# A change to a kernel

A Trainium2 kernel in raw Bass. Each change is traced through the code before it is run; then its result is given, and at the end why.

## The inputs

From the reference program:

~~~python
D_MODEL = 1024
BATCH = 1
SEQ = 512
DEPTH = 1
LRU_WIDTH = D_MODEL * 5 // 4
LRU_HEADS = 10
LRU_HEAD_DIM = LRU_WIDTH // LRU_HEADS
LRU_C = 8.0
LRU_CONV = 4
POOL_WIDTH = D_MODEL
POOL_WINDOWS = (2, 4, 8, 16)
POOL_GROUPS = len(POOL_WINDOWS)
POOL_GROUP_DIM = POOL_WIDTH // POOL_GROUPS
N_BRANCHES = 2
IN_WIDTH = LRU_WIDTH + POOL_WIDTH + N_BRANCHES * D_MODEL
D_FF = D_MODEL * 11 // 4
FFN_CONV = 3
RMS_EPS = 1e-6
SSM_WIDTH = 512
SSM_GROUP = 16
SSM_GROUPS = SSM_WIDTH // SSM_GROUP
SSM_STATE = 64
ATT_HEADS = 8
ATT_HEAD_DIM = 64
ATT_WIDTH = ATT_HEADS * ATT_HEAD_DIM
KV_LATENT = 128
IDX_HEADS = 4
IDX_HEAD_DIM = 64
TOPK_MAX = 256
Q_BLOCK = 128
FFN_HIDDEN = ((-(-8 * D_MODEL // 3) + 255) // 256) * 256
IN_SIZES = (SSM_WIDTH, ATT_WIDTH, KV_LATENT, IDX_HEADS * IDX_HEAD_DIM, IDX_HEAD_DIM, IDX_HEADS, D_MODEL, D_MODEL)
D_IN = sum(IN_SIZES)
EPS = 1e-6
_drawn_inputs = setup_inputs
def setup_inputs(seed=0):
    out = dict(first_inputs(seed))
    for name, value in second_inputs(seed + 1).items():
        if name != "x":
            out[name + "_2"] = value
    return out
def setup_inputs(seed=0):
    import zlib
    import numpy as np
    out = dict(_drawn_inputs(seed))
    spreads = {}
    factors = {'b_gate': 8.0,
     'ba_f': 8.0,
     'bx_f': 8.0,
     'ba_b': 8.0,
     'bx_b': 8.0,
     'b_pool': 8.0,
     'conv_f_b': 7.528,
     'b_mod_2': 5.779,
     'norm1_g_2': 8.0,
     'ssm_a_re_2': 64.0,
     'ssm_a_im_2': 64.0,
     'ssm_log_dt_2': 64.0,
     'ssm_b_re_2': 64.0,
     'ssm_b_im_2': 64.0,
     'ssm_c_re_2': 64.0,
     'ssm_c_im_2': 64.0,
     'b_ssm_glu_2': 46.898,
     'kv_norm_g_2': 8.0,
     'idx_k_norm_g_2': 8.0,
     'norm2_g_2': 3.892}
    for name, (base, spread) in spreads.items():
        noise = np.random.default_rng([zlib.crc32(name.encode()), seed]).standard_normal(out[name].shape)
        drawn = base * np.exp(spread * noise) if base else spread * noise
        out[name] = jnp.asarray(drawn.astype(out[name].dtype))
    for name, factor in factors.items():
        out[name] = (out[name] * factor).astype(out[name].dtype)
    return out
~~~

## The kernel

This version passes the check below. Parts that the changes do not touch are left out, as marked.

~~~python
from contextlib import ExitStack
import numpy as np
import concourse.bass as bass
from concourse import mybir
F32 = mybir.dt.float32
F32R = mybir.dt.float32r
ALU = mybir.AluOpType
ACT = mybir.ActivationFunctionType
S = 512
UB = 8
# ... lines 11 to 20 stand in the diff
NBANK = 8
NSLOT = 76
VECS = [
# ... lines 24 to 34 left out
    NV += _c
SMALL = [("t0", 20), ("t1", 20), ("t2", 20), ("t3", 20), ("half8", 20), ("neg8", 20), ("mag", 16),
         ("pc", 144), ("ps", 144), ("dt", 16), ("ang", 16), ("kk", 16), ("rr", 16), ("lre", 16),
# ... lines 38 to 44 stand in the diff
    SOFF[_n] = _o
    _o += _c
NSML = _o
# ... lines 48 to 59 left out
NMB, NMC = 5, 10
SHIFT_UNITS = [*range(133, 137), *range(181, 185)]
def mod_home(u):
    return ("mb", u % NMB) if u < 24 else ("mc", (u - 24) % NMC)
# ... lines 64 to 69 left out
TAPS = 4
# ... lines 71 to 78 left out
class Book:
    def __init__(self):
        self.events, self.gone, self.home, self.before, self.real = {}, {}, {}, {}, False
    def note(self, name, event):
        if self.real:
            assert self.events[name] == event, name
        else:
            assert name not in self.events, name
            self.events[name] = event
# ... lines 88 to 90 left out
    def at(self, *name):
        return self.events[name] if self.real else self.events.get(name, (None, 0))
    def freed(self, *name):
        most = {}
        for b in self.before[name]:
            for sem, n in self.gone[b] if self.real else self.gone.get(b, ()):
                if n > most.get(id(sem), (sem, 0))[1]:
                    most[id(sem)] = (sem, n)
        return list(most.values())
class Sig:
    def __init__(self, book, sem, by=1):
        self.book, self.sem, self.by, self.n = book, sem, by, 0
    def tick(self, name=None, *freed):
        self.n += self.by
        if name:
            self.book.note(name, (self.sem, self.n))
        self.release(*freed)
        return self.sem, self.by
    def note(self, *name):
        self.book.note(name, (self.sem, self.n))
    def release(self, *freed):
        for f in freed:
            self.book.free(f, (self.sem, self.n))
    def now(self):
        return self.sem, self.n
class Eng:
    def __init__(self, eng):
        self.eng, self.seen = eng, {}
    def wait_ge(self, *events):
        for sem, value in events:
            if value > self.seen.get(id(sem), 0):
                self.seen[id(sem)] = value
                self.eng.wait_ge(sem, value)
class Counting:
    def done(self, *args, **kw):
        return self
    then_inc = wait_ge = matmul = transpose = activation = preload_act_table = dma_start = done
# ... lines 128 to 135 stand in the diff
            if b % UB == 0:
                out += self.ahead(b)
# ... lines 138 to 149 stand in the diff
            x_d, w_d, mod_d, vec_d, cst_d, edge_d)
# ... lines 151 to 156 stand in the diff
        def sig(name, by=1):
            s = Sig(book, top.enter_context(nc.semaphore(name)), by)
            self.sigs.append(s)
            return s
        self.sigs = []
        self.pe_done, self.act_done = sig("pe_done"), sig("act_done")
        self.dve_done, self.pool_done = sig("dve_done"), sig("pool_done")
        self.w_hi, self.w_neg = sig("w_hi"), sig("w_neg")
        self.w_lo = [sig(f"w_lo{i}", 16) for i in range(NLO)]
        self.raw_in = [sig(f"raw_in{i}", 16) for i in range(NRAW)]
# ... lines 167 to 179 left out
        def sb(name, shape, dt=F32):
            return top.enter_context(nc.sbuf_tensor(name, shape, dt))
# ... lines 182 to 190 left out
        self.raw = sb("raw", [128, NRAW, UB * 128])
        self.whi = sb("whi", [128, NHI, UB * 128], F32R)
        self.wlo = sb("wlo", [128, NLO, UB * 128], F32R)
# ... lines 194 to 198 left out
        self.made = {}
        self.bank = {}
    def vc(self, name, j=0, n=1):
        return self.vec[:, VOFF[name] + j:VOFF[name] + j + n]
    def sm(self, name, j=0, n=1):
        if name == "lamr":
            return self.lams[:, j:j + n]
        return self.sml[:, SOFF[name] + j:SOFF[name] + j + n]
    def place(self, i, n):
        if (i, n) not in self.made:
            self.made[i, n] = [self.nc.alloc_sbuf_tensor_at(
                f"pl_{k}{i}_{n}", [128, n * S], t, offset=self.base + 4 * S * i)[:, :]
                for k, t in (("f", F32), ("r", F32R))]
        return self.made[i, n]
    def sb(self, *name):
        return self.place(*self.book.home[name])[0]
    def sr(self, *name):
        return self.place(*self.book.home[name])[1]
    def powers(self):
# ... lines 218 to 223 stand in the diff
    def factor(self, n, t=0, cols=1):
        if n == 3:
            return self.sm("r2", t, cols)
        return self.sm("r", 4 * ROOTS.index(3 if n == "g" else n) + t, cols)
def layout(k):
    home, before = k.book.home, k.book.before
    free = [(i, None) for i in range(k.slots)]
    def put(name, i, n, old):
        assert name not in home, name
        home[name] = (i, n)
        before[name] = [o for o in dict.fromkeys(old) if o is not None]
    def take(*name):
        i, old = free.pop(0)
        put(name, i, 1, [old])
    def run(names, n, top=False):
        have = dict(free)
        i = next(i for i in sorted(have, reverse=top) if all(i + j in have for j in range(n)))
        free[:] = [f for f in free if not i <= f[0] < i + n]
        if len(names) == 1:
            put(names[0], i, n, [have[i + j] for j in range(n)])
        else:
            w = n // len(names)
            for j, name in enumerate(names):
                put(name, i + w * j, w, [have[i + w * j + q] for q in range(w)])
    def give(*name):
        i, n = home[name]
        free.extend((i + j, name) for j in range(n))
    def pair(*name):
        take(*name, "hi")
        take(*name, "lo")
    def give_pair(*name):
        give(*name, "hi")
        give(*name, "lo")
# ... lines 257 to 347 left out
        run([(n,)], w, top=True)
# ... lines 349 to 537 left out
    assert not [c for c in "dsgau" if next(steps[c], "end") != "end"]
# ... lines 539 to 543 left out
    for m in range(8):
        give_pair("mg2", m)
    rows(5)
    normed(5, "h5")
    for m in range(8):
# ... lines 549 to 562 stand in the diff
        take("xg", m)
    for m in range(8):
        squares(6, m)
    rows(6)
    take("row", 6)
def tensor_engine(k, T):
    at, sb, sr, sm, done = k.at, k.sb, k.sr, k.sm, k.pe_done
    queries = k.queries
    matmul, transpose = T.eng.matmul, T.eng.transpose
# ... lines 572 to 575 left out
    def take(*tile):
        i, old = free.pop(0)
        k.bank[tile] = i
        k.book.before[tile] = [old] if old else []
        T.wait_ge(*k.freed(*tile))
        return k.banks[i]
    def give(*tile):
        free.append((k.bank[tile], tile))
# ... lines 584 to 589 stand in the diff
            T.wait_ge(at("w_hi_part"), at("w_lo_part"))
        elif j == 0 or (u, j) == (0, UB // 2):
            T.wait_ge(at("w_hi", u), at("w_lo", u))
        T.wait_ge(at(pair, kk, "hi"))
        matmul(out, wh, sr(pair, kk, "hi"), start=start, stop=False)
        matmul(out, wl, sr(pair, kk, "hi"), start=False, stop=False)
        T.wait_ge(at(pair, kk, "lo"))
        mm = matmul(out, wh, sr(pair, kk, "lo"), start=False, stop=stop)
        if stop or j == UB - 1:
            mm.then_inc(*done.tick(tile if stop else None))
        if j == UB - 1:
            done.note("unit", u)
    def tile(w, m, ks, pair, norms=()):
        if (w, m) in ready:
            return
        out = take(w, m)
        for kk in ks:
            if norms and kk == ks[-1]:
                sums(norms, 0)
            block((w, m), kk, pair, out, kk == ks[0], kk == ks[-1])
        give(w, m)
    def first(tiles, pair, between={}):
        outs = []
        for kk in range(8):
# ... lines 614 to 622 left out
    def in_turn(tiles, pair, between, first=8):
        last = [(0, kk) for kk in range(first, 8)]
# ... lines 625 to 627 left out
        outs = {}
        for n, kk in order:
# ... lines 630 to 638 left out
    def sums(norms, m, first=0, last=7):
# ... lines 640 to 642 left out
        for i, n in enumerate(norms):
            T.wait_ge(at("sq", n, m) if m == last and n != 1 else at("sq_part", n, m))
            for t in range(4):
                c = 4 * i + t
                mm = matmul(b[:, c:c + 1], sb("sq", n, m)[:, 128 * t:128 * t + 128], k.ones[:, 0:1],
# ... lines 648 to 652 left out
    def sums_of(n, rows):
        b = take("sums", n)
        T.wait_ge(at("sq", n, 0))
        for t in range(4):
            mm = matmul(b[:, t:t + 1], sb("sq", n, 0)[0:rows, 128 * t:128 * t + 128],
# ... lines 658 to 660 left out
    def shift_cols(i):
        b = take("shift_cols", i)
        T.wait_ge(at("shift_sum", i))
        for n in range(4):
            mm = matmul(b[:, n:n + 1], sb("shift", i)[:, 128 * n:128 * n + 128], k.ones[:, 0:1],
# ... lines 666 to 668 left out
    def sums_once(*norms):
        b = take("sums", norms[0])
        for i, n in enumerate(norms):
            T.wait_ge(at("sq_part", n, 0))
            for t in range(4):
                mm = matmul(b[:, 4 * i + t:4 * i + t + 1], sb("sq", n, 0)[:, 128 * t:128 * t + 128],
# ... lines 675 to 689 left out
        for _ in range(n):
# ... lines 691 to 804 left out
                               sb("tt", q)[:, 128 * i + 32 * n:128 * i + 32 * n + 32],
# ... lines 806 to 823 left out
    def dsa():
# ... lines 825 to 893 left out
        for hp in range(4):
            yield from scores(hp)
            for hh in (2 * hp, 2 * hp + 1):
                for q in range(4):
                    b = take("p_turn", hh, q)
                    for t in range(q, 4):
                        T.wait_ge(at("p_part", hh, t))
                        mm = transpose(b[:, 128 * t:128 * t + 128],
# ... lines 902 to 907 left out
            for q in range(4):
                for h, hh in enumerate((2 * hp, 2 * hp + 1)):
                    T.wait_ge(at("pt", hh, q), at("vt", q))
                    mm = matmul(b[64 * h:64 * h + 64, 128 * q:S],
# ... lines 912 to 940 left out
    def glu():
        for m in range(8):
            bs = [take("w_ssm_glu_2", 8 + m), take("w_ssm_glu_2", m)]
# ... lines 944 to 953 left out
    for c in ORDER:
        next(steps[c], None)
    first([("w_out_2", m) for m in range(2)], "mg2")
    for m in range(2, 8):
        tile("w_out_2", m, range(8), "mg2")
    done.release(*[("mg2", i, h) for i in range(8) for h in ("hi", "lo")])
# ... lines 960 to 971 stand in the diff
        for i in range(2):
            t = 2 * h + i
            mm = matmul(b[:, i:i + 1], sb("sq", 6, 0)[:, 128 * t:128 * t + 128], k.ones[:, 0:1],
                        start=i == 0, stop=False)
        mm.then_inc(*done.tick(None, ("sq", 6, 0)))
    def sums_last(h):
        b = k.ps("sums", 6, h)
        T.wait_ge(at("sq", 6, 7, h))
        for i in range(2):
            t = 2 * h + i
            mm = matmul(b[:, i:i + 1], sb("sq", 6, 7)[:, 128 * t:128 * t + 128], k.ones[:, 0:1],
                        start=False, stop=i == 1)
        mm.then_inc(*done.tick(("sums", 6, h), ("sq", 6, 7)))
        give("sums", 6, h)
    def half_rows(h, copy=0):
        b = take("rows", 6, h, copy)
        T.wait_ge(at("inv_rms", 6, h))
        for i in range(2):
            mm = matmul(b[:, 128 * i:128 * i + 128],
                        k.factor(6, 2 * h + i).broadcast_to([128, 128]), k.ident, start=True, stop=True)
        mm.then_inc(*done.tick(("rows", 6, h, copy)))
        give("rows", 6, h, copy)
    def last_tile(between):
        begin = len(k.plan)
# ... lines 996 to 1003 stand in the diff
                        T.wait_ge(at("w_hi", u), at("w_lo", u))
# ... lines 1005 to 1011 stand in the diff
                    mm.then_inc(*done.tick(("last", h)))
# ... lines 1013 to 1020 stand in the diff
    half_rows(1)
    half_rows(1, 1)
    assert len(k.plan) == NBLK
def scalar_engine(k, A):
    at, sb, sr, ps, freed, vc, sm, done = k.at, k.sb, k.sr, k.ps, k.freed, k.vc, k.sm, k.act_done
    queries = k.queries
# ... lines 1027 to 1036 stand in the diff
            rounded_half(u)
            if u in BY_VECTOR:
                continue
            act(k.wlo[:, u % NLO, :], k.raw[:, u % NRAW, :], ACT.Copy, scale=-1.0).then_inc(
                *k.w_neg.tick(("w_neg", u)))
    def weights(n):
        rounded_weights(units.due(n))
    def square(n, m, src, made, scale=1.0, last=False):
        if last:
            A.eng.preload_act_table(ACT.Sqrt)
        A.wait_ge(at(*made), *freed("sq", n, m))
        act(sb("sq", n, m), src, ACT.Square, scale=scale).then_inc(*done.tick(("sq", n, m)))
# ... lines 1049 to 1052 left out
    def rounded(pair, m, src, made):
        A.wait_ge(at(*made), *freed(pair, m, "hi"))
        act(sr(pair, m, "hi"), src, ACT.Copy).then_inc(*done.tick((pair, m, "hi")))
    def factorless(pair, m, src, made, gain, *gained):
        A.wait_ge(at(*made), at(*gained), *freed(pair, m, "hi"))
        act(sr(pair, m, "hi"), src, ACT.Copy, scale=gain).then_inc(*done.tick((pair, m, "hi")))
    def normed(n, pair, shift=None, between={}):
# ... lines 1060 to 1065 left out
            act(sm("sh", 4 * i, 4), ps("shift_cols", i)[:, 0:4], ACT.Copy).then_inc(
                *done.tick(("shift_made", i), ("shift_cols", i)))
        for m in range(8):
            A.wait_ge(at("nf", n, m), *freed(pair, m, "hi"))
            act(sr(pair, m, "hi"), sb("nf", n, m), ACT.Identity if shift else ACT.Copy,
                **({"bias": shift(m)} if shift else {})).then_inc(*done.tick((pair, m, "hi")))
# ... lines 1072 to 1181 left out
        act(sb("cond", i), sb("cond", i), ACT.Silu).then_inc(*done.tick(("cond", i)))
# ... lines 1183 to 1219 left out
                    act(sb("stt")[32 * r:32 * r + 32, 128 * i + 32 * r:128 * i + 128],
                        ps("s5_taps", q)[32 * i:32 * i + 32, 0:128 - 32 * r], ACT.Copy).then_inc(
                        *done.tick(("tt_made", q) if (i, r) == (3, TAPS - 1) else None))
# ... lines 1223 to 1358 left out
            act(sb("side", m), ps("w_ssm_glu_2", 8 + m), ACT.Sigmoid,
                bias=vc("b_ssm_glu_2", 8 + m)).then_inc(
                *done.tick(("glu_gate", m), ("w_ssm_glu_2", 8 + m)))
# ... lines 1362 to 1383 left out
        square(5, m, sb("xz", m), ("x", 5, m))
# ... lines 1385 to 1390 left out
    for j in range(22):
        if j > 1:
            weights(8)
        if j == 1:
            rounded_weights(units.ahead())
        if j < 2:
            A.wait_ge(at("gate_2_scaled", j), at("shift_made", 1), *freed("f2", j))
            act(sb("f2", j), ps("w_ffn_gate_2", j), ACT.Silu, bias=sm("sh", 4 + 2 * j)).then_inc(
                *done.tick(("silu", j), ("w_ffn_gate_2", j)))
        else:
            A.wait_ge(at("w_ffn_gate_2", j), *freed("f2", j))
            act(sb("f2", j), ps("w_ffn_gate_2", j), ACT.Silu).then_inc(
# ... lines 1403 to 1417 stand in the diff
        A.wait_ge(at("x", 6, 7, h), *freed("sq", 6, 7))
        act(sb("sq", 6, 7)[:, cols], sb("xz", 7)[:, cols], ACT.Square).then_inc(
            *done.tick(("sq", 6, 7, h)))
# ... lines 1421 to 1424 left out
    act(sb("row", 6)[:, 256:512], ps("rows", 6, 1, 1)[:, 0:256], ACT.Copy).then_inc(
        *done.tick(("row", 6)))
    for m in (0, 7):
        A.wait_ge(at("x", 7, m, 1))
        A.eng.dma_start(k.out_d[m][:, 256:512], sb("xz", m)[:, 256:512]).then_inc(
            *k.y_out[1].tick(("y", m)))
def vector_engine(k, V):
    at, sb, sr, ps, freed, vc, sm, done = k.at, k.sb, k.sr, k.ps, k.freed, k.vc, k.sm, k.dve_done
    queries = k.queries
    tt, ts, stt = V.eng.tensor_tensor, V.eng.tensor_scalar, V.eng.scalar_tensor_tensor
    scan, copy, memset = V.eng.tensor_tensor_scan, V.eng.tensor_copy, V.eng.memset
    reciprocal = V.eng.reciprocal
    def add_square(n, m, last=7):
        if 0 < m <= last:
            V.wait_ge(at("sq", n, m), at("sq", n, 0), done.now())
            tt(sb("sq", n, 0), sb("sq", n, 0), sb("sq", n, m), ALU.add).then_inc(
                *done.tick(("sq_part", n, 0) if m == last else None, ("sq", n, m)))
    def square(n, m, x, made):
        V.wait_ge(at(*made), *freed("sq", n, m))
        tt(sb("sq", n, m), x, x, ALU.mult).then_inc(*done.tick(("sq", n, m)))
# ... lines 1445 to 1448 left out
    def rest(pair, m, src, *freed_by):
        V.wait_ge(at(pair, m, "hi"), *freed(pair, m, "lo"))
        tt(sr(pair, m, "lo"), src, sr(pair, m, "hi").bitcast(F32), ALU.subtract).then_inc(
            *done.tick((pair, m, "lo"), *freed_by))
# ... lines 1453 to 1456 left out
    def normed(n, pair, xname, made, gain, shift=None, between={}):
# ... lines 1458 to 1467 left out
                stt(sr(pair, m, "lo"), sb("nf", n, m), shift(m), sr(pair, m, "hi").bitcast(F32),
                    ALU.add, ALU.subtract).then_inc(*done.tick((pair, m, "lo"), ("nf", n, m)))
# ... lines 1470 to 1477 left out
            tt(sb("sq", 1, m), sb("sq", 1, m), sb("sq", 1, q), ALU.add).then_inc(
                *done.tick(("sq_part", 1, m) if q % 4 == 3 else None, ("sq", 1, q)))
# ... lines 1480 to 1518 left out
    for _, j in FIRST_IN:
# ... lines 1520 to 1595 left out
        f0, f1, f2 = (sb("pl", t)[:, 600 * q:600 * q + S + 16] for q in range(3))
# ... lines 1597 to 1644 left out
        dt, ang, kk, rr, lre, lim, den, ta, tb, cre, cim, mag = (
            sm(n, 0, 16) for n in ("dt", "ang", "kk", "rr", "lre", "lim", "den", "ta", "tb", "cre",
                                   "cim", "mag"))
# ... lines 1648 to 1741 left out
        down = [a[:, :, TAPS - 1::-1] for a in (lamr, lami)]
# ... lines 1743 to 1749 left out
        memset(sb("stt"), 0.0).then_inc(*done.tick(("taps_zero",)))
# ... lines 1751 to 1845 left out
    def mod_step(n=1):
        nonlocal steps
        for u in range(steps, steps + n):
# ... lines 1849 to 1851 left out
            last = 19 <= u < 24 or u >= 38
# ... lines 1853 to 1857 left out
    def mod_bias(first, n):
        V.wait_ge(at("mod_used", first + n - 1))
        tt(sm("mod", first, n), sm("mod", first, n), vc("b_mod_2", first, n), ALU.add).then_inc(
            *done.tick(("mod_cols", first)))
    def shift_part(i, part):
# ... lines 1863 to 1865 left out
        for q in range(8):
            col, raw = sm("mod", 24 * i + q), k.raw[:, u % NRAW, 128 * q:128 * q + 128]
# ... lines 1868 to 1891 left out
    def factorless_rest(m, pair="v2", xname="x", made=2, gain=None):
        V.wait_ge(at("x", made, m), at(pair, m, "hi"), *freed(pair, m, "lo"))
        stt(sr(pair, m, "lo"), sb(xname, m), vc("g_ffn", m) if gain is None else gain,
            sr(pair, m, "hi").bitcast(F32), ALU.mult, ALU.subtract).then_inc(
            *done.tick((pair, m, "lo")))
# ... lines 1897 to 1922 left out
        tt(g, g, sb("up", 22 + j), ALU.mult).then_inc(*done.tick(None, ("up", 22 + j)))
        halves("act1", j, g)
    def subtracted(u):
# ... lines 1926 to 1932 stand in the diff
        if j:
            glu_1(j - 1)
        up(22 + j)
        if j == 21:
            subtracted(BY_VECTOR[1])
        if 0 < j < 11:
            mod_step()
        if j == 11:
            mod_step(2)
            mod_bias(0, 24)
            V.wait_ge(at("mod_cols", 0))
# ... lines 1944 to 1950 left out
    units = Units(NLO, BY_VECTOR[2])
    units.blocks = BLK_DOWN
    def weights(n):
        for u in units.due(n):
            if u in BY_VECTOR:
                subtracted(u)
# ... lines 1957 to 2000 left out
    def s5():
        for step, q in PLACES:
# ... lines 2003 to 2005 left out
                re, im = ps("bu", 0, q), ps("bu", 1, q)
# ... lines 2007 to 2014 left out
            elif step == "c":
                for turned, z, last in (("turned_re", q1, "scan_re"), ("turned_im", q3, "scan_im")):
                    V.wait_ge(at(turned, q), at("mags_in"))
                    for i in range(4):
                        cols = slice(128 * i, 128 * i + 128)
# ... lines 2020 to 2137 left out
            f = sb("side", m)
# ... lines 2139 to 2148 left out
            stt(sb("side", m), ps("w_ssm_glu_2", m), vc("b_ssm_glu_2", m), sb("side", m), ALU.add,
                ALU.mult).then_inc(*done.tick(("glu_out", m), ("w_ssm_glu_2", m)))
# ... lines 2151 to 2161 left out
    def gated_add(col, m, w, old, new):
        V.wait_ge(at(w, m), at("x_back_2", m) if old == 4 else at("x", old, m))
        stt(sb("xz", m), ps(w, m), sm("mod", col + m), sb("xz", m), ALU.mult, ALU.add).then_inc(
            *done.tick(("x", new, m), (w, m)))
    mod_step(3)
    mod_bias(24, 16)
    V.wait_ge(at("mod_cols", 0), at("mod_cols", 24))
    stt(sm("gs2", 0, 8), sm("mod", 32, 8), 1.0, vc("norm2_g_2", 0, 8), ALU.add, ALU.mult).then_inc(
        *done.tick(("gain2",)))
    V.wait_ge(at("gain2"))
    for m in range(8):
        gated_add(16, m, "w_out_2", 4, 5)
        add_square(5, m)
        factorless_rest(m, "v5", "xz", 5, sm("gs2", m))
# ... lines 2176 to 2178 left out
    subtracted(185)
    def pair_scaled(j):
        V.wait_ge(at("row", 5))
        scaled(5, ("w_ffn_gate_2", j), ("gate_2_scaled", j), False)
# ... lines 2183 to 2191 stand in the diff
            stt(sb("f2", j), ps("w_ffn_up_2", j), sm("sh", 5 + 2 * j), sb("f2", j), ALU.add,
                ALU.mult).then_inc(*done.tick(("f2", j), ("w_ffn_up_2", j)))
# ... lines 2194 to 2218 stand in the diff
        reciprocal(r, r).then_inc(*done.tick(("inv_rms", 6, h)))
        for m in range(2 * h, 8):
            V.wait_ge(at("rows", 6, h, 0), at("x", 6, 7, h) if m == 7 else at("x", 6, m))
            if m < 2:
                V.wait_ge(at("xg", m))
            x = sb("xz", m)[:, cols]
            stt(x, x, vc("final_g_2", m), ps("rows", 6, h, 0)[:, 0:256], ALU.mult,
                ALU.mult).then_inc(*done.tick(("x", 7, m, h)))
def gpsimd_engine(k, P):
    at, sb, sr, freed, done = k.at, k.sb, k.sr, k.freed, k.pool_done
    tt = P.eng.tensor_tensor
    units = Units(NLO, 2)
    def halves(due):
        for u in due:
            if u in BY_VECTOR:
                continue
            P.wait_ge(at("w_neg", u))
            P.eng.dma_start(k.wlo[:, u % NLO, :].bitcast(F32), k.raw[:, u % NRAW, :],
                            accum_op=ALU.add).then_inc(*k.w_lo[u % NLO].tick(("w_lo", u)))
    def weights(n):
        halves(units.due(n))
# ... lines 2240 to 2281 left out
        for _ in range(6):
# ... lines 2283 to 2304 left out
    def glu():
        for m in range(8):
# ... lines 2307 to 2310 left out
            P.wait_ge(at("glu_out", m), at("sg", m))
            tt(sb("side", m), sb("side", m), sb("sg", m), ALU.mult).then_inc(
                *done.tick(("side", m), ("sg", m)))
            yield
    steps = {"d": dsa(), "s": s5(), "g": gates(), "a": att_proj(), "u": glu()}
    left = {"g": 64, "a": 16}
    for c in ORDER:
        if c in left:
            left[c] -= 1
        if left.get(c, 0) >= 0:
# ... lines 2321 to 2327 stand in the diff
        tt(sb("xz", m)[:, cols], sb("xg", m)[:, cols], sb("row", 6)[:, cols], ALU.mult).then_inc(
            *done.tick(("x", 7, m, 1)))
# ... lines 2330 to 2343 stand in the diff
    def normed():
        for u in units.ahead():
            load(u + NRAW)
        weights(32)
    def load_x(m):
        dma(sb("x0", m), k.x_d[m]).then_inc(*k.x_in[m].tick(("x0", m)))
    load_x(0)
    dma(k.raw[:, 0, 512:1024], k.w_d[0][:, 512:1024]).then_inc(*k.raw_in[0].tick(("raw", 0)))
# ... lines 2352 to 2358 left out
    dma(k.vec[:, 8:NV], k.vec_d[:, 8:NV]).then_inc(*k.vec_in.tick(("vec",)))
    dma(k.tri, k.cst_d[1]).then_inc(*k.tri_in.tick(("tri",)))
    for u in units.ahead():
        load(u + NRAW)
    dma(k.edge, k.edge_d).then_inc(*k.edge_in.tick(("edge",)))
# ... lines 2364 to 2374 left out
    def load_mod(n=1):
        nonlocal loads
        for u in range(loads, loads + n):
            last = u - (NMB if u < 24 else NMC)
# ... lines 2379 to 2381 left out
            dma(sb(*mod_home(u)), k.mod_d[u]).then_inc(*k.mod_in[i].tick(("mod", u)))
# ... lines 2383 to 2390 left out
                    sb("stt")[32 * j:32 * j + 32]).then_inc(
# ... lines 2392 to 2418 left out
        dma(sb("cond", i), k.cond_d).then_inc(*k.cond_in.tick(("cond_row", i)))
# ... lines 2420 to 2488 left out
        for _ in range(6):
# ... lines 2490 to 2513 left out
            dma(sb("xz", m), k.xs_d[m]).then_inc(*k.x_in[m].tick(("x_back_2", m)))
# ... lines 2515 to 2518 left out
    def load_gate(g):
        Q.wait_ge(at("gate_out", g), *freed("sg", g))
        dma(sb("sg", g), k.spill_d[g]).then_inc(*k.gate_io[g].tick(("sg", g)))
# ... lines 2522 to 2534 left out
    left = {"g": 64}
    for c in ORDER:
        if c in left:
            left[c] -= 1
        if left.get(c, 0) >= 0:
            next(parts[c], None)
    weights(64)
    normed()
    for j in range(22):
        if j > 1:
# ... lines 2545 to 2551 stand in the diff
    for m in (2, 3, 4, 5, 6, 1):
        Q.wait_ge(at("x", 7, m, 1))
        dma(k.out_d[m][:, 256:512], sb("xz", m)[:, 256:512]).then_inc(*k.y_out[0].tick(("y", m)))
    for g in range(16):
        Q.wait_ge(at("sg", g))
    for m in range(8):
        Q.wait_ge(at("x_back_2", m))
    Q.wait_ge(at("y", 1), at("y", 7))
# ... lines 2560 to 2566 left out
        k.uk = k.sb("uk").rearrange("p (c n) -> p c n", c=2)
# ... lines 2568 to 2579 left out
def lay_out(inputs, plan):
# ... lines 2581 to 2587 left out
    mats = {n: one[n] for n in ("w_in", "p_a", "p_b", "w_out", "w_up", "w_down", "w_ssm_glu_2",
# ... lines 2589 to 2611 left out
        elif name in ("g_final", "final_g_2"):
# ... lines 2613 to 2620 left out
    for g, wd in enumerate((2, 4, 8, 16)):
        lo = np.clip(t - wd // 2, 0, S - 1)
        hi = np.clip(t + wd // 2 - 1, 0, S - 1)
        share = (wd / (hi - lo + 1)).astype(np.float32)
        edge[:, g, 0, 0:wd // 2] = share[0:wd // 2]
        edge[:, g, 1, 8 - wd // 2:8] = share[S - wd // 2:S]
    ssm = np.zeros((128, 4, 16, 32), np.float32)
    for c, name in enumerate(("ssm_b_re_2", "ssm_b_im_2", "ssm_c_re_2", "ssm_c_im_2")):
        a = one[name] if c < 2 else one[name].transpose(0, 2, 1)
# ... lines 2630 to 2635 stand in the diff
    mod = one["w_mod_2"].T.reshape(48, 128, 1024)
# ... lines 2637 to 2647 stand in the diff
    spill = nc.dram_tensor("spill", (16, 128, S), F32, kind="Internal").ap()
    tab = nc.dram_tensor("tab", (4, 128, 7 * S), F32, kind="Internal").ap()
    xs = nc.dram_tensor("xs", (8, 128, S), F32, kind="Internal").ap()
    return build(nc, *aps, spill, tab, xs, out)
def kernel(**inputs):
# ... lines 2653 to 2655 left out
    plan = program(nc)
# ... lines 2657 to 2660 left out
~~~

## The check

Each version is built for the chip and then run in the instruction-level simulator with its race detector on. The run must end, and the outputs must be finite and agree with the reference within bounds. A version can fail by a data race, a semaphore race, a deadlock, NaN or inf, wrong values, a read of memory that it has not written, or a refusal by the build. The simulator fills memory that was never written with NaN and refuses most reads of bytes that still belong to an earlier tile. The race detector takes semaphore waits and drains, with what follows from them, as order. Queue order serves between TensorE's matmuls and transposes, except in the row-tile case below; on another engine it does not order a compute instruction's write after an earlier compute instruction's read, whatever the distance. It also counts as data races, when nothing orders them, two engines on one PSUM bank and 32-partition quadrant, reads included; two matmuls from different row tiles of one tiling mode into one bank and quadrant; and two Pool instructions in which different Q7 cores both read or both write the same 16 partitions, the cores being counted from each operand's start partition. A wait on an engine's compute instruction covers its earlier compute instructions. Most reads of SBUF or PSUM bytes last written under another tensor's name are refused, padding included.

## Change 1, to the kernel above

~~~diff
--- before.py
+++ after.py
@@ -11,10 +11,37 @@
 NRAW = 4
 NHI = 4
 NLO = 4
-NBLK = 1976
+NBLK = 1880
 NUNIT = NBLK // UB
-BY_VECTOR = [2, *range(114, 138), *range(140, 146), *range(169, 177), 185, *range(188, NUNIT)]
+NP = 6
+NPASS = 4
+SW = 128 * NP
+STR_AT = 207
+NRAWS = NUNIT + 4 * NPASS
+NHIS = NUNIT + 7 * NPASS
+BY_VECTOR = [2, *range(114, 138), *range(140, 146), *range(169, 177), 185, *range(188, NHIS)]
 BLK_DOWN = 888
+A11, A22, A12, A21 = range(4)
+COMBOS = [((A11,), "bz", 1, "b", 1), ((A22,), "bz", 0, "b", 0), ((A11, A12), "by", 1, "a", 1),
+          ((A11, A22), "bu", 0, "d", 0), ((A21, A22), "bx", 0, "c", 0), ((A12, A22), "by", 0, "a", 0),
+          ((A21, A11), "bx", 1, "c", 1)]
+TAKEN_FROM = (5, 6)
+BY_POOL = (3, 5, 6)
+SUM_HOME = {2: ("ssum", 0), 3: ("ssum", 1), 4: ("ssum", 2), 5: ("ssum", 1), 6: ("ssum", 0)}
+def hi_place(u):
+    return u if u < STR_AT else u + 7 * NPASS
+def raw_place(h):
+    if h < STR_AT:
+        return h
+    assert h >= STR_AT + 7 * NPASS
+    return h - 3 * NPASS
+def combo_of(h):
+    n = h - STR_AT
+    return divmod(n, 7) if 0 <= n < 7 * NPASS else None
+def combo_place(q, c):
+    return STR_AT + 7 * q + c
+def quarter_place(q, s):
+    return STR_AT + 4 * q + s
 EPS = 1e-6
 NEG = -3.0e38
 BIG = 1.0e30
@@ -38,7 +65,7 @@
          ("lim", 16), ("den", 16), ("ta", 16), ("tb", 16), ("cre", 16), ("cim", 16),
          ("mod", 48), ("gs1", 8), ("gs2", 8), ("r1", 4), ("r2", 4), ("r", 28), ("wi", 16), ("m8", 8),
          ("need", 1), ("nm", 16), ("rsm", 16), ("lami", 80), ("ckr", 64), ("cki", 64),
-         ("mag4", 16), ("sh", 8)]
+         ("mag4", 16), ("sh", 8), ("ngate", 8)]
 SOFF = {}
 _o = 0
 for _n, _c in SMALL:
@@ -128,8 +155,8 @@
     tensor_tensor = tensor_scalar = scalar_tensor_tensor = tensor_tensor_scan = tensor_copy = done
     reciprocal = memset = max = match_replace = tensor_tensor_reduce = done
 class Units:
-    def __init__(self, depth, made=0):
-        self.blocks, self.next, self.depth = 0, made, depth
+    def __init__(self, depth, made=0, count=NHIS):
+        self.blocks, self.next, self.depth, self.count = 0, made, depth, count
     def due(self, n):
         out = []
         for b in range(self.blocks, self.blocks + n):
@@ -138,12 +165,12 @@
         self.blocks += n
         return out
     def ahead(self, b=None):
-        last = min((self.blocks if b is None else b) // UB + self.depth, NUNIT)
+        last = min((self.blocks if b is None else b) // UB + self.depth, self.count)
         out = list(range(self.next, last))
         self.next = max(self.next, last)
         return out
 class Kit:
-    def __init__(self, nc, top, x_d, w_d, mod_d, cond_d, vec_d, cst_d, edge_d, ssm_d, uk_d, spill_d,
+    def __init__(self, nc, top, x_d, w_d, mod_d, cond_d, vec_d, cst_d, edge_d, ssm_d, uk_d, ws_d, spill_d,
                  tab_d, xs_d, out_d):
         self.nc = nc
         self.x_d, self.w_d, self.mod_d, self.vec_d, self.cst_d, self.edge_d = (
@@ -151,6 +178,7 @@
         self.cond_d, self.xs_d = cond_d, xs_d
         self.ssm_d, self.uk_d, self.spill_d, self.tab_d, self.out_d = (
             ssm_d, uk_d, spill_d, tab_d, out_d)
+        self.ws_d = ws_d
         self.plan = []
         self.book = book = Book()
         self.at, self.freed = book.at, book.freed
@@ -218,6 +246,12 @@
         return self.sb("scp")[:, 0:1280].rearrange("p (c k i n) -> p c k i n", c=2, k=5, i=4)
     def ps(self, *name):
         return self.banks[self.bank[name]]
+    def combined(self, c):
+        return self.sb(*SUM_HOME[c])[:, 0:SW]
+    def moving(self, tile, half, p, part):
+        if tile == "bu":
+            return self.sr("bu", p)[:, 256 * (part == "lo"):256 * (part == "lo") + 256]
+        return self.sr(tile, p, part)[:, 256 * half:256 * half + 256]
     def queries(self, *name, t):
         i, c = ((1, 384), (2, 0), (1, 0), (0, 0))[t]
         return self.sb(*name, i)[:, c:c + 128 * (t + 1)]
@@ -549,14 +583,37 @@
         give_pair("v5", m)
     give("row", 5)
     give("shift", 1)
+    for u in range(38, 40):
+        give(*mod_home(u))
+    for i in range(3):
+        run([("ssum", i)], 2)
     for j in range(22):
         take("f2", j)
-        pair("act2", j)
-        give("f2", j)
-        if j == 11:
-            for i in range(NMC):
-                give("mc", i)
-            give("cond", 1)
+        if j >= 2 * NP:
+            pair("act2", j)
+            give("f2", j)
+        elif j % 2:
+            p = j // 2
+            for i in range(2):
+                take("bs", p, i)
+            for n in ("bx", "bz", "by"):
+                pair(n, p)
+            take("bu", p)
+            give("f2", j - 1)
+            give("f2", j)
+            for i in range(2):
+                give("bs", p, i)
+        if 1 <= j < 9:
+            give(*mod_home(39 + j))
+            if j == 8:
+                give("cond", 1)
+        if j == 2 * NP:
+            for p in range(NP):
+                for n in ("bx", "bz", "by"):
+                    give_pair(n, p)
+                give("bu", p)
+            for i in range(3):
+                give("ssum", i)
     for m in range(8):
         give_pair("h5", m)
     for m in range(2):
@@ -584,6 +641,7 @@
     def block(tile, kk, pair, out, start, stop):
         u, j = divmod(len(k.plan), UB)
         k.plan.append((tile[0], kk, tile[1]))
+        u = hi_place(u)
         c = slice(128 * j, 128 * j + 128)
         wh, wl = k.whi[:, u % NHI, c], k.wlo[:, u % NLO, c]
         if u == 0 and j == 0:
@@ -960,12 +1018,38 @@
     in_turn(FIRST_FFN_2, "v5", {(1, 2): [lambda: sums_once(5)],
                                 (1, 6): [lambda: to_rows(5), lambda: shift_cols(1)]}, first=7)
     done.release(*[("v5", m, h) for m in range(8) for h in ("hi", "lo")])
+    def seven_products(q):
+        outs = {}
+        for c, (_, moving, half, bank, side) in enumerate(COMBOS):
+            h = combo_place(q, c)
+            if bank not in outs:
+                outs[bank] = take("seven", q, bank)
+            out = outs[bank][:, 256 * side:256 * side + 256]
+            T.wait_ge(at("w_hi", h), at("w_lo", h))
+            for p in range(NP):
+                w = slice(128 * p, 128 * p + 128)
+                wh, wl = k.whi[:, h % NHI, w], k.wlo[:, h % NLO, w]
+                T.wait_ge(at(moving, p, "hi"))
+                matmul(out, wh, k.moving(moving, half, p, "hi"), start=p == 0, stop=False)
+                matmul(out, wl, k.moving(moving, half, p, "hi"), start=False, stop=False)
+                T.wait_ge(at(moving, p, "lo"))
+                mm = matmul(out, wh, k.moving(moving, half, p, "lo"), start=False, stop=p == NP - 1)
+            mm.then_inc(*done.tick(("seven", q, c)))
+            done.note("unit", h)
+        for bank in outs:
+            give("seven", q, bank)
     for j in range(22):
         tile("w_ffn_gate_2", j, range(8), "h5")
         tile("w_ffn_up_2", j, range(8), "h5")
+        if j == 2 * NP:
+            assert len(k.plan) == STR_AT * UB
+            for q in range(NPASS):
+                seven_products(q)
+            done.release(*[(n, p, h) for n in ("bx", "by", "bz") for p in range(NP) for h in ("hi", "lo")],
+                         *[("bu", p) for p in range(NP)])
     done.release(*[("h5", i, h) for i in range(8) for h in ("hi", "lo")])
     for m in range(7):
-        tile("w_ffn_down_2", m, range(22), "act2")
+        tile("w_ffn_down_2", m, range(2 * NP, 22), "act2")
     def sums_others(h):
         b = take("sums", 6, h)
         T.wait_ge(at("sq_part", 6, 0))
@@ -996,8 +1080,9 @@
         for h in range(2):
             cols = slice(256 * h, 256 * h + 256)
             out = take("last", h)
-            for kk in range(22):
-                u, j = divmod(begin + kk, UB)
+            for kk in range(2 * NP, 22):
+                u, j = divmod(begin + kk - 2 * NP, UB)
+                u = hi_place(u)
                 if h == 0:
                     k.plan.append(("w_ffn_down_2", kk, 7))
                     if j == 0:
@@ -1005,7 +1090,7 @@
                 c = slice(128 * j, 128 * j + 128)
                 wh, wl = k.whi[:, u % NHI, c], k.wlo[:, u % NLO, c]
                 hi, lo = sr("act2", kk, "hi")[:, cols], sr("act2", kk, "lo")[:, cols]
-                matmul(out[:, 0:256], wh, hi, start=kk == 0, stop=False)
+                matmul(out[:, 0:256], wh, hi, start=kk == 2 * NP, stop=False)
                 matmul(out[:, 0:256], wl, hi, start=False, stop=False)
                 mm = matmul(out[:, 0:256], wh, lo, start=False, stop=kk == 21)
                 if kk == 21:
@@ -1013,8 +1098,8 @@
                     give("last", h)
                 for step in between.get((h, kk), ()):
                     step()
-    last_tile({(0, 15): [lambda: sums_others(0), lambda: sums_others(1)],
-               (1, 4): [lambda: sums_last(0)], (1, 7): [lambda: half_rows(0)]})
+    last_tile({(1, 14): [lambda: sums_others(0), lambda: sums_others(1)],
+               (1, 16): [lambda: sums_last(0)], (1, 19): [lambda: half_rows(0)]})
     keep_warm(480)
     sums_last(1)
     keep_warm(128)
@@ -1027,10 +1112,23 @@
     act = A.eng.activation
     units = Units(NHI, NHI)
     def rounded_half(u):
-        A.wait_ge(at("raw", u))
+        if combo_of(u):
+            q, c = combo_of(u)
+            if c < 2:
+                r = quarter_place(q, COMBOS[c][0][0])
+                A.wait_ge(at("raw", r))
+                src = k.raw[:, r % NRAW, 0:SW]
+            else:
+                A.wait_ge(at("ssum", q, c))
+                src = k.combined(c)
+            A.wait_ge(at("unit", u - NHI))
+            act(k.whi[:, u % NHI, 0:SW], src, ACT.Copy).then_inc(*k.w_hi.tick(("w_hi", u)))
+            return
+        r = raw_place(u)
+        A.wait_ge(at("raw", r))
         if u >= NHI:
             A.wait_ge(at("unit", u - NHI))
-        act(k.whi[:, u % NHI, :], k.raw[:, u % NRAW, :], ACT.Copy).then_inc(
+        act(k.whi[:, u % NHI, :], k.raw[:, r % NRAW, :], ACT.Copy).then_inc(
             *k.w_hi.tick(("w_hi", u)))
     def rounded_weights(due):
         for u in due:
@@ -1403,15 +1501,26 @@
                 *done.tick(("silu", j), ("w_ffn_gate_2", j)))
         if j > 1:
             weights(8)
-        rounded("act2", j, sb("f2", j), ("f2", j))
+        if j >= 2 * NP:
+            rounded("act2", j, sb("f2", j), ("f2", j))
+        elif j % 2:
+            p = j // 2
+            rounded("bz", p, sb("bs", p, 0), ("bs", p, 0))
+            A.wait_ge(at("bs", p, 1), *freed("bu", p))
+            act(sr("bu", p)[:, 0:256], sb("bs", p, 1)[:, 0:256], ACT.Copy).then_inc(
+                *done.tick(("bu", p, "hi")))
+            rounded("bx", p, sb("f2", j - 1), ("f2_summed", j - 1))
+            rounded("by", p, sb("f2", j), ("f2_summed", j))
+        if j == 2 * NP:
+            weights(8 * 7 * NPASS)
     for m in range(7):
-        weights(22)
+        weights(22 - 2 * NP)
         square(6, m, sb("xz", m), ("x", 6, m))
         if m < 2:
             A.wait_ge(*freed("xg", m))
             act(sb("xg", m), sb("xz", m), ACT.Copy, scale=vc("final_g_2", m)).then_inc(
                 *done.tick(("xg", m)))
-    weights(22)
+    weights(22 - 2 * NP)
     A.eng.preload_act_table(ACT.Sqrt)
     for h in range(2):
         cols = slice(256 * h, 256 * h + 256)
@@ -1926,7 +2035,15 @@
         V.wait_ge(at("w_hi", u))
         if u - NLO not in BY_VECTOR:
             V.wait_ge(at("unit", u - NLO))
-        tt(k.wlo[:, u % NLO, :], k.raw[:, u % NRAW, :], k.whi[:, u % NHI, :].bitcast(F32),
+        if combo_of(u):
+            q, c = combo_of(u)
+            r = quarter_place(q, COMBOS[c][0][0])
+            src = k.raw[:, r % NRAW, 0:SW] if c < 2 else k.combined(c)
+            tt(k.wlo[:, u % NLO, 0:SW], src, k.whi[:, u % NHI, 0:SW].bitcast(F32),
+               ALU.subtract).then_inc(*done.tick(("w_lo", u), *[SUM_HOME[c]] if c > 1 else []))
+            return
+        r = raw_place(u)
+        tt(k.wlo[:, u % NLO, :], k.raw[:, r % NRAW, :], k.whi[:, u % NHI, :].bitcast(F32),
            ALU.subtract).then_inc(*done.tick(("w_lo", u)))
     for j in range(22):
         up(j)
@@ -2183,9 +2300,73 @@
         scaled(5, ("w_ffn_up_2", j), ("up_2_scaled", j), j == 1)
     normed(5, "h5", "xz", ("x", 5), lambda m: sm("gs2", m), lambda m: sm("mod", 24 + m),
            {4: lambda: pair_scaled(0), 7: lambda: pair_scaled(1)})
+    def combined(q, c):
+        first, second = (quarter_place(q, s) for s in COMBOS[c][0])
+        V.wait_ge(at("raw", first), at("raw", second))
+        last = combo_place(q - 1, 6 if c == 2 else c)
+        V.wait_ge(*([at("w_hi", last), at("w_lo", last)] if q else freed(*SUM_HOME[c])))
+        tt(k.combined(c), k.raw[:, first % NRAW, 0:SW], k.raw[:, second % NRAW, 0:SW],
+           ALU.add).then_inc(*done.tick(("ssum", q, c)))
+    into = {m: at("x", 5, m) for m in range(8)}
+    def seven_into(m, cols, q, bank, src, col):
+        V.wait_ge(into[m])
+        x = sb("xz", m)[:, cols]
+        stt(x, k.ps("seven", q, bank)[:, src], sm(*col), x, ALU.mult, ALU.add).then_inc(
+            *done.tick(None, ("seven", q, bank)))
+        into[m] = done.now()
+    left, right, whole = slice(0, 256), slice(256, 512), slice(0, 512)
+    def seven_evicted(q, c):
+        m, n = 2 * q, 2 * q + 1
+        if c in (1, 3, 5, 6):
+            V.wait_ge(at("seven", q, c))
+        if c == 1:
+            seven_into(m, whole, q, "b", whole, ("mod", 40 + m))
+            seven_into(n, whole, q, "b", whole, ("mod", 40 + n))
+        elif c == 3:
+            seven_into(n, right, q, "d", left, ("mod", 40 + n))
+            seven_into(m, left, q, "d", left, ("mod", 40 + m))
+        elif c == 5:
+            seven_into(m, left, q, "a", right, ("ngate", m))
+            seven_into(m, whole, q, "a", whole, ("mod", 40 + m))
+        elif c == 6:
+            seven_into(n, right, q, "c", left, ("ngate", n))
+            seven_into(n, whole, q, "c", whole, ("mod", 40 + n))
+    def seven_step(h):
+        for q, c in [combo_of(h + 2)] if combo_of(h + 2) else []:
+            if c in (2, 4):
+                combined(q, c)
+        subtracted(h)
+        if combo_of(h - NLO):
+            seven_evicted(*combo_of(h - NLO))
+    def lo_place(h):
+        if h < STR_AT:
+            subtracted(h)
+        else:
+            seven_step(h)
+    def pair_sums(j):
+        p, a, b = j // 2, sb("f2", j - 1), sb("f2", j)
+        z, w = sb("bs", p, 0), sb("bs", p, 1)
+        V.wait_ge(at("f2", j - 1), at("f2", j), *freed("bs", p, 0), *freed("bs", p, 1))
+        tt(z[:, 0:256], b[:, 0:256], a[:, 0:256], ALU.subtract).then_inc(*done.tick())
+        tt(z[:, 256:512], a[:, 256:512], b[:, 256:512], ALU.subtract).then_inc(
+            *done.tick(("bs", p, 0)))
+        tt(w[:, 0:256], a[:, 0:256], b[:, 256:512], ALU.add).then_inc(*done.tick(("bs", p, 1)))
+        tt(a[:, 256:512], a[:, 0:256], a[:, 256:512], ALU.add).then_inc(
+            *done.tick(("f2_summed", j - 1)))
+        tt(b[:, 0:256], b[:, 0:256], b[:, 256:512], ALU.add).then_inc(*done.tick(("f2_summed", j)))
+    def pair_rests(j):
+        p = j // 2
+        rest("bz", p, sb("bs", p, 0), ("bs", p, 0))
+        u = sr("bu", p)
+        V.wait_ge(at("bu", p, "hi"))
+        tt(u[:, 256:512], sb("bs", p, 1)[:, 0:256], u[:, 0:256].bitcast(F32), ALU.subtract).then_inc(
+            *done.tick(("bu", p, "lo"), ("bs", p, 1)))
+        rest("bx", p, sb("f2", j - 1), ("f2", j - 1))
+        rest("by", p, sb("f2", j), ("f2", j))
     for j in range(22):
+        behind = 7 * NPASS if j > 2 * NP else 0
         if j > 2:
-            subtracted(184 + 2 * j)
+            lo_place(184 + 2 * j + behind)
         V.wait_ge(at("silu", j), at("w_ffn_up_2", j))
         if j < 2:
             V.wait_ge(at("up_2_scaled", j))
@@ -2194,25 +2375,40 @@
         else:
             tt(sb("f2", j), ps("w_ffn_up_2", j), sb("f2", j), ALU.mult).then_inc(
                 *done.tick(("f2", j), ("w_ffn_up_2", j)))
+        if j % 2 and j < 2 * NP:
+            pair_sums(j)
         if j == 1:
             subtracted(188)
         elif j > 1:
-            subtracted(185 + 2 * j)
-        rest("act2", j, sb("f2", j), ("f2", j))
-        if 4 <= j < 12:
+            lo_place(185 + 2 * j + behind)
+        if j >= 2 * NP:
+            rest("act2", j, sb("f2", j), ("f2", j))
+        elif j % 2:
+            pair_rests(j)
+        if 1 <= j < 9:
             mod_step()
-    mod_bias(40, 8)
-    V.wait_ge(at("mod_cols", 40))
-    for m in range(8):
-        for u in range(228 + (22 * m + 7) // 8, min(228 + (22 * m + 29) // 8, NUNIT)):
-            subtracted(u)
+        if j == 8:
+            mod_bias(40, 8)
+            V.wait_ge(at("mod_cols", 40))
+            ts(sm("ngate", 0, 8), sm("mod", 40, 8), -1.0, None, ALU.mult).then_inc(
+                *done.tick(("ngate",)))
+            V.wait_ge(at("ngate"))
+        if j == 2 * NP:
+            for h in range(186 + 2 * j, 186 + 2 * j + 7 * NPASS):
+                seven_step(h)
+    made = 228 + 7 * NPASS
+    for m in range(8):
+        for h in range(made, min(hi_place(225 + (10 * m + 29) // 8 + 1), NHIS)):
+            subtracted(h)
+            made = h + 1
         if m < 7:
-            gated_add(40, m, "w_ffn_down_2", 5, 6)
-            add_square(6, m, 6)
+            V.wait_ge(into[m], at("w_ffn_down_2", m))
+            stt(sb("xz", m), ps("w_ffn_down_2", m), sm("mod", 40 + m), sb("xz", m), ALU.mult,
+                ALU.add).then_inc(*done.tick(("x", 6, m), ("w_ffn_down_2", m)))
     for h in range(2):
         cols = slice(256 * h, 256 * h + 256)
         x7, r = sb("xz", 7)[:, cols], k.factor(6, 2 * h, 2)
-        V.wait_ge(at("last", h), at("x", 5, 7))
+        V.wait_ge(at("last", h), into[7])
         stt(x7, ps("last", h)[:, 0:256], sm("mod", 47), x7, ALU.mult, ALU.add).then_inc(
             *done.tick(("x", 6, 7, h), ("last", h)))
         V.wait_ge(at("root", 6, h))
@@ -2321,7 +2517,23 @@
             next(steps[c], None)
     weights(64)
     normed()
-    weights(42 * 8 - 16 + 8 * 22)
+    weights(42 * 8 - 16)
+    def combined(q, c):
+        first, second = (quarter_place(q, s) for s in COMBOS[c][0])
+        P.wait_ge(at("raw", first), at("raw", second))
+        if c == 3:
+            P.wait_ge(*([at("w_lo", combo_place(q - 1, 5))] if q else freed(*SUM_HOME[c])))
+        else:
+            P.wait_ge(at("w_lo", combo_place(q, c - 2 if c == 5 else 2)))
+        tt(k.combined(c), k.raw[:, first % NRAW, 0:SW], k.raw[:, second % NRAW, 0:SW],
+           ALU.subtract if c in TAKEN_FROM else ALU.add).then_inc(*done.tick(("ssum", q, c)))
+    for q in range(NPASS):
+        for c in BY_POOL:
+            combined(q, c)
+    for m in range(1, 7):
+        P.wait_ge(at("sq", 6, m), at("sq", 6, 0), done.now())
+        tt(sb("sq", 6, 0), sb("sq", 6, 0), sb("sq", 6, m), ALU.add).then_inc(
+            *done.tick(("sq_part", 6, 0) if m == 6 else None, ("sq", 6, m)))
     cols = slice(256, 512)
     for m in range(2):
         P.wait_ge(at("row", 6), at("xg", m), at("sq", 6, m))
@@ -2330,14 +2542,33 @@
 def sync_engine(k, Q):
     at, sb, sr, freed = k.at, k.sb, k.sr, k.freed
     dma = Q.eng.dma_start
-    units = Units(NRAW - 1)
+    units = Units(NRAW - 1, 0, NRAWS)
+    def used_up(r):
+        n = r - STR_AT
+        if 0 <= n < 4 * NPASS:
+            q, s = divmod(n, 4)
+            for c, combo in enumerate(COMBOS):
+                if s in combo[0]:
+                    if c < 2:
+                        h = combo_place(q, c)
+                        Q.wait_ge(at("w_lo", h), at("w_hi", h))
+                    else:
+                        Q.wait_ge(at("ssum", q, c))
+        else:
+            h = r if r < STR_AT else r + 3 * NPASS
+            Q.wait_ge(at("w_lo", h), at("w_hi", h))
     def load(u):
-        if u < NUNIT:
+        if STR_AT <= u < STR_AT + 4 * NPASS:
+            used_up(u - NRAW)
+            dma(k.raw[:, u % NRAW, 0:SW], k.ws_d[u - STR_AT]).then_inc(
+                *k.raw_in[u % NRAW].tick(("raw", u)))
+        elif u < NRAWS:
             if u >= NRAW:
-                Q.wait_ge(at("w_lo", u - NRAW), at("w_hi", u - NRAW))
+                used_up(u - NRAW)
             if u - NRAW in SHIFT_UNITS:
                 Q.wait_ge(at("shift_used", u - NRAW))
-            dma(k.raw[:, u % NRAW, :], k.w_d[u]).then_inc(*k.raw_in[u % NRAW].tick(("raw", u)))
+            dma(k.raw[:, u % NRAW, :], k.w_d[u if u < STR_AT else u - 4 * NPASS]).then_inc(
+                *k.raw_in[u % NRAW].tick(("raw", u)))
     def weights(n):
         for u in units.due(n):
             load(u + NRAW)
@@ -2545,7 +2776,7 @@
             weights(16)
         if j < 8:
             load_mod()
-    weights(8 * 22)
+    weights(8 * 4 * NPASS + 8 * (22 - 2 * NP))
     for m in range(8):
         Q.wait_ge(at("x", 7, m, 0))
         dma(k.out_d[m][:, 0:256], sb("xz", m)[:, 0:256]).then_inc(*k.y_out[0].tick())
@@ -2630,6 +2861,13 @@
         a = a.reshape(16, 2, 64, 16)
         for g in range(2):
             ssm[64 * g:64 * g + 64, c, :, 16 * g:16 * g + 16] = a[:, g].transpose(1, 0, 2)
+    ws = np.zeros((4 * NPASS, 128, SW), np.float32)
+    down = mats["w_ffn_down_2"]
+    for q in range(NPASS):
+        for s, (i, j) in ((A11, (0, 0)), (A22, (1, 1)), (A12, (0, 1)), (A21, (1, 0))):
+            for p in range(NP):
+                kk, m = 128 * (2 * p + j), 128 * (2 * q + i)
+                ws[4 * q + s, :, 128 * p:128 * p + 128] = down[kk:kk + 128, m:m + 128]
     uk = np.zeros((128, 2, 512), np.float32)
     uk[:, 0, :] = one["w_uk_2"].reshape(128, 512)
     uk[:, 1, :] = one["w_uv_2"].reshape(128, 512)
@@ -2637,11 +2875,11 @@
     cond = np.broadcast_to(f["c_2"].reshape(1, 1024), (128, 1024))
     x = f["x"][0].T.reshape(8, 128, S)
     arrays = {"x": x, "w": stream, "mod": mod, "cond": cond, "vec": vec, "cst": cst, "edge": edge, "ssm": ssm,
-              "uk": uk}
+              "uk": uk, "ws": ws}
     return {k: np.ascontiguousarray(a) for k, a in arrays.items()}
 SHAPES = {"x": (8, 128, S), "w": (NUNIT, 128, UB * 128), "mod": (48, 128, 1024), "cond": (128, 1024),
           "vec": (128, NV), "cst": (2, 128, 128), "edge": (128, 4, 2, 8), "ssm": (128, 4, 16, 32),
-          "uk": (128, 2, 512)}
+          "uk": (128, 2, 512), "ws": (4 * NPASS, 128, SW)}
 def program(nc):
     aps = [nc.dram_tensor(f"in_{n}", s, F32, kind="ExternalInput").ap() for n, s in SHAPES.items()]
     out = nc.dram_tensor("out_t", (8, 128, S), F32, kind="ExternalOutput").ap()
~~~

### Trace

1. The hunks in order.
 - Constants: `NBLK` 1976 to 1880, with `STR_AT` 207, `NRAWS`, `NHIS`, `COMBOS` and the place functions. `SMALL` gains `ngate` (8 columns).
 - `Units` gains `count`. `Kit` gains `ws_d`, `combined` and `moving`.
 - Layout: slots for `ssum`, `bs`, `bx`, `bz`, `by`, `bu`. `act2` exists only from j = 12. The `mc` slots are freed earlier.
 - Tensor engine: `seven_products` in four PSUM banks per pass. The down tiles run over kk 12..21, and the `last_tile` hooks move.
 - Scalar engine: `rounded_half` by combination, and rounding of `bz`, `bu`, `bx`, `by`.
 - Vector engine: `subtracted`, `combined`, `seven_into`, `seven_step`, `pair_sums`, `pair_rests`. The mod steps move to j = 1..8.
 - Pool: three combinations per pass, and the `sq` sums for norm 6.
 - Sync: quarter loads with `used_up`. Host: the `ws` array.

2. Counts. 1880/8 = 235 units. Down previously took 8·22 = 176 blocks and gate with up 44·8 = 352, so gate began at 1976 − 528 = 1448. After j = 12 the plan holds 1448 + 13·16 = 1656 = 207·8, which satisfies `assert len(k.plan) == STR_AT * UB`. Down now takes 8·10 = 80, and 1448 + 352 + 80 = 1880. These close.

3. Algebra. With a = f2[even] and b = f2[odd], `z` is [bL−aL | aR−bR] and `w` is aL+bR. `a` becomes [aL | aL+aR] and `b` becomes [bL+bR | bR]. The seven products are A11(aR−bR), A22(bL−aL), (A11+A12)bR, (A11+A22)(aL+bR), (A21+A22)aL, (A12−A22)(bL+bR) and (A21−A11)(aL+aR). Evictions add bank b whole to both rows, bank d to m left and n right, bank a whole to m with its right half negated into m left, and bank c whole to n with its left half negated into n right. That is Strassen's scheme with correct signs. `ws` fills A_ij from kk = 2p+j and m = 2q+i, which agrees.

4. PSUM. Does the second `start=p == 0` in a bank damage the first group? The Trainium skill's PSUM page says the flag clears bits and leaves data, and the first side has finished all six p by then. Vector reads bank b only after `at("seven", q, c)` for c = 1, d after 3, a after 5 and c after 6, so both sides are complete. A later pass reaches a bank through `T.wait_ge(*k.freed(*tile))`, with both evictions releasing it. No bank conflict appears.

5. Slots. At j = 11 there are five finished pairs at 7 slots (35), `ssum` 6, two f2 and nine new (`bs` 2, six for the three pairs, `bu` 1), which makes 52. With `h5` 16 and `xz` 8 the total is 76, and `NSLOT = 76`. At j = 12 it is 42 + 6 + 16 + 8 + 1 + 2 = 75. It fits exactly if nothing else is live. The widths of `mc` and `cond` are in lines left out, but both are given back by j = 8.

6. Weight order. Vector reaches 207 at j = 11 through `lo_place(185 + 2 * j + behind)`, and there `combo_of(209)` = (0, 2) starts `combined(0, 2)`. At j = 12 it does 208 and 209, then the loop runs h = 210..237. At j = 13, `184 + 26 + 28` = 238, so nothing is skipped. Scalar's 209 waits for `ssum` (0, 2), which Vector made at h = 207. Raw 211 replaces quarter 207 after c0's `w_lo` and `w_hi` and the sums of c2, c3 and c6. Pool's c6 waits for `w_lo` of c2, produced at h = 209. Combination 214, the first of pass 1, needs only raw 211 and unit 210. No cycle is visible.

7. `SUM_HOME` reuse. Home 1: c5 waits `w_lo` of c3, and the next c3 waits `w_lo` of c5. Home 0: c6 waits `w_lo` of c2, and the next c2 waits for c6. Home 2: c4 waits for the previous c4. `subtracted` waits on `w_hi` before it ticks `w_lo`, so Scalar's read is covered too. `wlo` reuse on BY_VECTOR units rests on the `w_hi` wait, since Scalar waited `unit` u−4 first.

8. `pair_sums`, first trip j = 1, p = 0. The only wait is `V.wait_ge(at("f2", j - 1), at("f2", j), *freed("bs", p, 0), *freed("bs", p, 1))`. Five Vector instructions follow with no wait between them:
 - I1 `tt(z[:, 0:256], b[:, 0:256], a[:, 0:256], ...)` reads bL and aL.
 - I2 `tt(z[:, 256:512], a[:, 256:512], b[:, 256:512], ...)` reads aR and bR.
 - I3 writes `w` from aL and bR.
 - I4 `tt(a[:, 256:512], a[:, 0:256], a[:, 256:512], ALU.add)` writes aR.
 - I5 `tt(b[:, 0:256], ...)` writes bL.
 Is I4's write of aR ordered after I2's read of aR? Each instruction increments `dve_done`, but none of I2..I5 waits on it. `done.tick()` only counts and attaches an increment. The bytes are exactly the same: columns 256..511 of the f2 slot for j−1.

9. Could anything else order the pair? Step 8's opening wait precedes I2, so it says nothing about I2's end. The VectorE page describes a pipeline drain between operations but calls it a start-to-start gap and not a data-visibility fence. The check states that on engines other than TensorE, queue order does not order a write after an earlier read, whatever the distance. I5 against I1 on bL is a second instance, four instructions apart. The surrounding code supplies such waits itself: `add_square` waits `done.now()`, and `seven_into` waits `into[m]`. So I2/I4 and I1/I5 are unordered, at all six odd j from 1 to 11.

10. Remaining places. `pair_rests` reads the summed f2 after the `bx` and `by` "hi" events, and Scalar waited `f2_summed` before making them, so that read is ordered. The `bu` low half waits `("bu", p, "hi")`, which follows `("bs", p, 1)`. `ngate` is written before `V.wait_ge(at("ngate"))` and read later. `seven_into` chains its read-modify-writes through `into[m]`. Pool's `sq` sums wait both squares and `done.now()`, all in SBUF. Operands are legal: Pool touches no PSUM, and each `stt` has one PSUM tensor input.

11. Weighing. Arithmetic, banks, ring places and slot counts close as far as the printed lines show. The in-place sums in `pair_sums` do not: a read and a later write of the same 256 columns on Vector, with no semaphore wait or explicit drain between them. This is met on every schedule at j = 1, before any of the seven products. The forecast is a data race reported on the f2 tile, I2's read against I4's write or I1's against I5's.

Verdict before the run: it fails with a data race (chance of passing: 8 in 100).

### Result

The version passed the check. It also gave the right result on a Trainium2 chip.

## Why change 1 passed

A near version failed with a data race:

~~~text
PsumBankConflict: PSUM bank conflict (core 0): DVE READ(ps5) and the earlier PE WRITE(ps5) both use PSUM bank 5, partitions 0-31, and nothing orders them: the earlier instruction is PE instruction #5617 and engine DVE is only synchronized with PE instructions through #5581.
Prior Instruction I-6812 :  PE Matmult out=[dt.float32@ps5_set:[[512, 128], [1, 256]]] in=[dt.float32r@pl_r48_1_188_set:[[512, 128], [1, 256]], dt.float32r@whi_set+640:[[4096, 128], [1, 128]]] start_tensor_calc=False stop_tensor_calc=True tile_size=(128, 128) tile_position=(0, 0)  update:S[pe_done]++1
[cut]
~~~

From that version to this one:

~~~diff
--- before.py
+++ after.py
@@ -2324,11 +2324,11 @@
             seven_into(n, whole, q, "b", whole, ("mod", 40 + n))
         elif c == 3:
-            seven_into(m, left, q, "a", right, ("ngate", m))
             seven_into(n, right, q, "d", left, ("mod", 40 + n))
             seven_into(m, left, q, "d", left, ("mod", 40 + m))
         elif c == 5:
-            seven_into(n, right, q, "c", left, ("ngate", n))
+            seven_into(m, left, q, "a", right, ("ngate", m))
             seven_into(m, whole, q, "a", whole, ("mod", 40 + m))
         elif c == 6:
+            seven_into(n, right, q, "c", left, ("ngate", n))
             seven_into(n, whole, q, "c", whole, ("mod", 40 + n))
     def seven_step(h):
~~~

The riskiest place is the early eviction of a bank whose other half TensorE still fills. Bank "a" takes combination 2 in columns 256 to 511 and combination 5 in 0 to 255. Bank "c" takes 4 and 6. `if c in (1, 3, 5, 6): V.wait_ge(at("seven", q, c))`, with "a" read only under `c == 5` and "c" only under `c == 6`, puts each read after the bank's last write.

The near version read "a" under `c == 3`. Its message fits likely pass 0: `whi_set+640` is p = 5 in ring place 0, and 207 + 5 = 212 is a multiple of 4; the output starts at column 0. Each combination is 18 matmuls, and 5617 − 5581 = 36: VectorE had waited for combination 3, while the write belonged to combination 5. Its read of "c" under `c == 5` against combination 6 has the same fault; the message does not show it.

The PSUM page and the check decide: two engines on one bank and quadrant collide even on disjoint columns.

The same-engine overwrites in `pair_sums` raised nothing. Why is not shown; one possible reason is that I4 and I5 themselves read the bytes they overwrite.

The trace in hindsight. Step 9 is the one that misled the forecast: "So I2/I4 and I1/I5 are unordered". It took the check's sentence on a write after an earlier read as enough to decide these pairs. The run reported none, at six odd j, and the chip's result was right, so that sentence alone did not settle them.

Step 11 calls the sums in-place, but no step weighed what that means for `tt(a[:, 256:512], a[:, 0:256], a[:, 256:512], ALU.add)` and `tt(b[:, 0:256], b[:, 0:256], ...)`: each reads its target bytes itself. They also left out the PSUM page's statement that VectorE's queue is strict FIFO; the drain warning cited there is measured for a read after a write, the other direction. The waits that step 9 calls "such waits", in `add_square` and `seven_into`, also guard a read of what the previous instruction wrote, so they are no precedent for this pair. Neither proves the pair ordered by the check's wording.

Step 11 said the unordered pair is met on every schedule, and the verdict left 8 in 100 for passing, which was too strong. Step 4 read the bank waits correctly, but did not rank them as the chief risk. The recounted figures in steps 2 and 5 hold.

To carry over. When two accumulation groups share a PSUM bank and quadrant in different columns, and TensorE does not wait for the other engine's read of the first before it starts the second, check that the other engine's first read waits for the last matmul of both groups. A VectorE write after its own earlier read, in place, was not reported here, so such a pair alone does not make a failure certain.
